# A change to a kernel

A Trainium2 kernel in raw Bass. Each change is traced through the code before it is run; then its result is given, and at the end why.

## The inputs

From the reference program:

~~~python
D_MODEL = 1024
BATCH = 1
SEQ = 1024
DEPTH = 2
GRID_W = 64
CTX_LEN = 256
ROPE_THETA = 10000.0
Q_BLOCK = 128
EPS = 1e-6
HALF_WIDTH = D_MODEL // 2
A_HEAD_DIM = 64
A_HEADS = HALF_WIDTH // A_HEAD_DIM
A_KV_HEADS = 2
A_WIDTH = A_HEADS * A_HEAD_DIM
A_KV_WIDTH = A_KV_HEADS * A_HEAD_DIM
B_HEAD_DIM = 128
B_HEADS = HALF_WIDTH // B_HEAD_DIM
B_WIDTH = B_HEADS * B_HEAD_DIM
B_CONV = 3
B_CHUNK = 128
IN_EVEN = A_WIDTH + 2 * A_KV_WIDTH + 4 * B_WIDTH + 4 * B_HEADS
MIX_EVEN = A_WIDTH + B_WIDTH
C_HEAD_DIM = 64
C_V_DIM = 2 * C_HEAD_DIM
C_HEADS = HALF_WIDTH // C_V_DIM
C_WIDTH = C_HEADS * C_V_DIM
D_HEADS = 4
D_Q_LORA = 256
D_KV_LORA = 128
D_NOPE = 64
D_ROPE = 32
D_V_DIM = HALF_WIDTH // D_HEADS
D_WIDTH = D_HEADS * D_V_DIM
IN_ODD = 3 * C_WIDTH + D_Q_LORA + D_KV_LORA + D_ROPE
MIX_ODD = C_WIDTH + D_WIDTH
N_EXPERTS = 32
N_GROUPS = 4
TOP_K = 2
D_EXPERT = 512
MOE_BLOCK = 128
kernel_name = "hybrid_gqa_mlstm_diffattn_mla_moe_prefix_dit"
~~~

The reference program's inputs, by name, type and shape:

~~~text
x: float32 [1, 1024, 1024]
c: float32 [1, 1024]
ctx: float32 [1, 256, 1024]
c_ctx: float32 [1024]
w_ada: float32 [2, 1024, 6144]
b_ada: float32 [2, 6144]
g_mix: float32 [2, 1024]
g_ffn: float32 [2, 1024]
e_w_in: float32 [1, 1024, 2832]
e_w_out: float32 [1, 1024, 1024]
e_g_q: float32 [1, 64]
e_g_k: float32 [1, 64]
e_conv_w: float32 [1, 3, 1024]
e_conv_b: float32 [1, 1024]
e_b_gates: float32 [1, 16]
e_g_h: float32 [1, 512]
o_w_in: float32 [1, 1024, 1952]
o_w_out: float32 [1, 1024, 1024]
o_g_qc: float32 [1, 64]
o_g_kc: float32 [1, 64]
o_lam: float32 [1, 4, 64]
o_g_sub: float32 [1, 128]
o_g_cq: float32 [1, 256]
o_w_uq: float32 [1, 256, 384]
o_g_ckv: float32 [1, 128]
o_w_ukv: float32 [1, 128, 768]
o_g_qd: float32 [1, 96]
o_g_kd: float32 [1, 96]
w_router: float32 [1024, 32]
b_router: float32 [32]
w1: float32 [2, 32, 1024, 512]
w3: float32 [2, 32, 1024, 512]
w2: float32 [2, 32, 512, 1024]
~~~

## The kernel

This version passes the check below. Parts that the changes do not touch are left out, as marked.

~~~python
import math
from contextlib import ExitStack
import numpy as np
import concourse.bass as bass
from concourse import mybir
F32 = mybir.dt.float32
I32 = mybir.dt.int32
U32 = mybir.dt.uint32
F32R = mybir.dt.float32r
ALU = mybir.AluOpType
ACT = mybir.ActivationFunctionType
AX = mybir.AxisListType
P = 128
D = 1024
KD = D // P
SEQ, CTX = 1024, 256
T = SEQ + CTX
NT, NTC = T // P, CTX // P
NTL = NT - NTC
# ... lines 20 to 22 left out
AH, AD, AKV = 8, 64, 2
BH, BD = 4, 128
AW, AKW, BW = AH * AD, AKV * AD, BH * BD
IN_EVEN = AW + 2 * AKW + 4 * BW + 4 * BH
# ... lines 27 to 32 left out
NE, NG, DE = 32, 4, 512
# ... lines 34 to 42 left out
FIXED = 2
# ... lines 44 to 49 left out
class Count:
# ... lines 51 to 59 left out
    def turn(self, i, per):
        if i is None:
            return
        self.start = self.base + self.k if not hasattr(self, "start") or self.start is None else self.start
        self.base, self.k, self.per = self.start + i * per, 0, per
    def turned(self, turns):
        assert self.k == self.per, (self.k, self.per)
        self.base, self.k, self.start = self.start + turns * self.per, 0, None
# ... lines 68 to 71 left out
def rstd(dve, c, out, v, s1, s2):
    def own():
        dve.wait_ge(*c.now())
    def weighed(to, y):
        if v.shape[1] == 1:
            dve.tensor_scalar(to, y, y, v, ALU.mult, ALU.mult).then_inc(*c.up())
        else:
            dve.tensor_tensor(to, y, y, ALU.mult).then_inc(*c.up())
            own()
            dve.tensor_tensor(to, to, v, ALU.mult).then_inc(*c.up())
# ... lines 82 to 99 left out
EARLY = 2 * D // 512
# ... lines 101 to 114 left out
def ada_load(eng, A, q, dst, done):
    layer, col = q // (NCHUNK // 2), q % (NCHUNK // 2) * 512
    eng.dma_start(dst, A["w_ada"][layer, :, col:col + 512].rearrange("(k p) n -> p k n", p=P)).then_inc(done, 16)
# ... lines 118 to 123 left out
W_QKV, W_GATES, W_Z, W_V = 0, AW + 2 * AKW, AW + 2 * AKW + 4 * BH, AW + 2 * AKW + 4 * BH + 2 * BW
W_COLUMNS = ((W_QKV, (0, AW + 2 * AKW), 0), (W_GATES, (IN_EVEN - 4 * BH, IN_EVEN), 0),
             (W_V, (AW + 2 * AKW + 2 * BW, IN_EVEN - 4 * BH), 1), (W_Z, (AW + 2 * AKW, AW + 2 * AKW + 2 * BW), 2))
def modulation(nc, g, A, L):
    with nc.cleanup_on_exit():
        last = nc.alloc_sbuf_tensor("wa_last", [P, KD * 512], F32)
# ... lines 130 to 141 left out
        turned, tanh_done, silu_done, picked = (nc.alloc_semaphore(n) for n in ("turned", "tanh_done", "silu_done", "picked"))
        x_sq = nc.alloc_semaphore("mod_x_sq")
        mod_mm, row_out, mod_turned = (nc.alloc_semaphore("mod_" + n) for n in ("mm", "row_out", "turned"))
        c = Count(nc, "dve_step")
        with nc.Block() as block:
# ... lines 147 to 160 left out
            def _(pe):
# ... lines 162 to 164 left out
                pe.transpose(ps_cols[:, 128:128 + COLS_B], rows_b[:, :], g.ident[0:COLS_B, 0:COLS_B]).then_inc(turned, 1)
                pe.wait_ge(silu_done, 1)
                pe.wait_ge(picked, 1)
                def turn(q):
                    pe.wait_ge(row_out, q + 1)
                    ada_turn(pe, L, ps_mt, 4 * q, mrow[:, q % 2, :], mod_turned)
                for q in range(EARLY):
# ... lines 172 to 175 left out
                    if q:
                        turn(q - 1)
                turn(EARLY - 1)
# ... lines 179 to 199 left out
            def _(dve):
                dve.memset(L.cs[:, :, :], 0.0).then_inc(*c.up())
                dve.wait_ge(turned, 1)
# ... lines 203 to 243 left out
def rope_pairs(dve, c, S, x3, out3, cos, sin):
    a, b = S.ra[:, 0:x3.shape[1], 0:cos.shape[2]], S.rb[:, 0:x3.shape[1], 0:cos.shape[2]]
    for first, second, op, at in ((cos, sin, ALU.subtract, 0), (sin, cos, ALU.add, 1)):
        dve.wait_ge(*c.now())
        dve.tensor_tensor(a, x3[:, :, 0::2], first, ALU.mult).then_inc(*c.up())
# ... lines 249 to 252 left out
def walk_tiles(eng, tile, c=None, per=0):
    tile(0, 0)
    tile(0, 1)
    with eng.Fori(0, PAIRS - 2) as j:
        if c:
            c.turn(j, per)
        tile(j + 1, 0)
        tile(j + 1, 1)
    if c:
        c.turned(PAIRS - 2)
    tile(PAIRS - 1, 0)
    tile(PAIRS - 1, 1)
def place_of(i, h):
    final = isinstance(i, int) and i == PAIRS - 1
    first = isinstance(i, int) and i == 0 and h == 0
    return first, final, final and h == 1, (i, 0) if h else (i - 1, 1), (i + 1, 0) if h else (i, 1)
def is_tile(i, h, n):
    return isinstance(i, int) and i * 2 + h == n
def modulation_of(g, layer, i, h, k):
    kind = 1 if isinstance(i, int) and i == 0 else 0
    return g.gain[:, layer, 0, k:k + 1, kind], g.mod[:, layer * 48 + V_SH1 * KD + k:layer * 48 + V_SH1 * KD + k + 1, kind]
def even_project(nc, g, A, L):
    QK = AW + AKW
    Z0, V0 = W_Z, W_V
    with nc.cleanup_on_exit():
# ... lines 278 to 296 left out
        def s(name):
            return nc.alloc_semaphore("ep_" + name)
# ... lines 299 to 314 left out
        with nc.Block() as block:
            @block.sync
            def _(sp):
# ... lines 318 to 342 left out
                assert (2 * SUMMED - 1) // 3 + 1 == NTL - 1
# ... lines 344 to 357 left out
            def _(pe):
                pe.sem_inc(qt_done, 1)
                def transposes(i, h):
                    pe.wait_ge(xh_ready, i * 2 + h + 1)
                    if not isinstance(i, int) or i > 0:
# ... lines 363 to 391 left out
                def turn_qk(i, h):
# ... lines 393 to 395 left out
                    to = h
                    if place_of(i, h)[2]:
                        to = 0
# ... lines 399 to 403 left out
                    for j in range(4):
                        pe.transpose(ps_ab[:, to, 0, j * P:(j + 1) * P], qkr[:, j * P:(j + 1) * P], g.ident)
                    pe.transpose(ps_ab[:, to, 1, 0:P], qkr[:, AW:AW + P], g.ident).then_inc(qt_done, 1)
                def tile(i, h):
                    first, final, last, before, after = place_of(i, h)
                    rows(i, h, (0, 1))
                    if not first:
# ... lines 411 to 424 left out
            def _(act):
                act.sem_inc(r_act, 3)
                def squares(i, h):
                    act.wait_ge(x_in[h], i * 16 + 16)
                    if not isinstance(i, int) or i > 0:
# ... lines 430 to 433 left out
                def modulate(i, h):
                    act.wait_ge(t_done, i * 4 + 2 * h + 2)
                    for k in range(8):
                        gain, shift = modulation_of(g, 0, i, h, k)
                        m = act.activation(hT[:, h, k, :], ps_ab[:, h, k // 4, (k % 4) * P:(k % 4 + 1) * P], ACT.Identity, scale=gain, bias=shift)
# ... lines 439 to 453 left out
                def channels_out(i, h, halves=(0, 1)):
# ... lines 455 to 457 left out
                    for half in halves:
                        act.wait_ge(z_done, i * 4 + 2 * h + half + 1)
                        for cc in range(4 * half, 4 * half + 4):
                            m = act.activation(L.zT[:, cc, bass.ds(i * 256 + h * P, P)], ps_ab[:, h, half, (cc % 4) * P:(cc % 4) * P + P], ACT.Identity,
                                               scale=L.halfw[:, cc + 8:cc + 9], bias=L.halfw[:, cc + 24:cc + 25])
# ... lines 463 to 478 left out
                act.sem_inc(vo_out, 16)
                act.sem_inc(qk_ready, 1)
                def tile(i, h):
                    first, final, last, before, after = place_of(i, h)
                    rows_out(i, h)
                    if not first:
# ... lines 485 to 499 left out
                act.sem_inc(x_sq, 2)
# ... lines 501 to 506 left out
            def _(dve):
                dve.sem_inc(r_dve, 1)
# ... lines 509 to 514 left out
                def rows_out(i, h):
# ... lines 516 to 518 left out
                    dve.tensor_tensor(L.gates[:, bass.ds(i * 2 + h, 1), :], ps_r[:, 1, 2 * AKW:2 * AKW + 4 * BH].unsqueeze(1),
                                      g.bc["e_b_gates"].unsqueeze(1), ALU.add).then_inc(r_dve, 1)
                def norm_rope(i, h):
# ... lines 522 to 532 left out
                    dve.sem_inc(qk_ready, 1)
# ... lines 534 to 562 left out
                def summed(u):
# ... lines 564 to 567 left out
                    for k in range(4 * half, 4 * half + 4):
                        for kind in range(2):
                            by, to = L.cs[:, k, kind:kind + 1], acc[n % 2][kind]
                            if k == 0:
                                m = dve.tensor_scalar(to, slabs[:, k, :], by, None, ALU.mult)
                            else:
                                dve.wait_ge(*c.but(1))
                                m = dve.scalar_tensor_tensor(out=to, in0=slabs[:, k, :], scalar=by, in1=to, op0=ALU.mult, op1=ALU.add)
                            m.then_inc(*c.up())
                    dve.wait_ge(*c.now())
                    dve.sem_inc(slab_used[half], 1)
# ... lines 579 to 581 left out
                def tile(i, h):
                    first, final, last, before, after = place_of(i, h)
# ... lines 584 to 587 left out
                    if not first:
# ... lines 589 to 607 left out
                dve.sem_inc(xh_ready, 2)
# ... lines 609 to 614 left out
def even_mlstm(nc, g, A, L):
    NC = 64
    def s(name):
        return nc.alloc_semaphore("ml_" + name)
    with nc.cleanup_on_exit():
# ... lines 620 to 622 left out
        cur = nc.alloc_sbuf_tensor("ml_cur", [P, 4, 4, BH], F32)
# ... lines 624 to 627 left out
        arena = nc.alloc_sbuf_tensor("ml_arena", [P, 4 * T], F32)
        spare = nc.alloc_sbuf_tensor("ml_spare", [P, 4 * 2 * BH * P], F32)
        bc = [room[:, 2 * n * BH * P:2 * (n + 1) * BH * P].rearrange("p (n f) -> p n f", n=2) for room in (spare, arena) for n in range(2)]
        row_dram = nc.dram_tensor("ml_rows", (2, 2, NC, P), F32, kind="Internal").ap()
        staging = nc.alloc_sbuf_tensor("ml_staging", [P, 4, 4, BH, P], F32)
        qs, ks, qa, tm = (staging[:, :, n, :, :] for n in range(4))
        RAW = (EARLY + SUMMED, LAST[0])
        units = [("whole", q) for q in range(*RAW)] + [("sums", 0, 4), ("sums", 4, 8), ("sums", 8, SUMMED)]
        LATE = len(units)
        VV, HW = 4 * BH * (P + 4), 2 * BH * P
        third = nc.alloc_sbuf_tensor("ml_third", [P, VV + 2 * HW], F32)
        tb = [L.hb[:, 2 * n:2 * n + 2, :].rearrange("p t n -> p (t n)").rearrange("p (a n) -> p a n", n=2 * P) for n in range(2)]
        vv = third[:, 0:VV].rearrange("p (b h e) -> p b h e", b=4, h=BH)
        sw, kg = (third[:, VV + n * HW:VV + (n + 1) * HW].rearrange("p (d h t) -> p d h t", d=2, h=BH) for n in range(2))
        wa = [staging[:, 2 * n:2 * n + 2, :, :, :].rearrange("p a b h t -> p (a b h t)").rearrange("p (k n) -> p k n", n=512) for n in (0, 1)]
        wa.append(arena[:, 0:KD * 512].rearrange("p (k n) -> p k n", n=512))
        wa.append(third[:, 0:KD * 512].rearrange("p (k n) -> p k n", n=512))
        wa.append(spare[:, 2 * 2 * BH * P:2 * 2 * BH * P + KD // 2 * 512].rearrange("p (k n) -> p k n", n=512))
        ARENA, THIRD = 3, 4
        assert LATE == 5
        wt = nc.alloc_sbuf_tensor("ml_wt", [P, 2, BH, P], F32)
        mrow = wt[:, :, :, :].rearrange("p d h t -> p d (h t)")
        C = nc.alloc_sbuf_tensor("ml_C", [P, 2, BH, P + 4], F32)
        dn = nc.alloc_sbuf_tensor("ml_dn", [P, 3, BH], F32)
        ps_s = nc.alloc_psum_tensor("ml_ps_s", [P, 2, 512], F32)
# ... lines 653 to 664 left out
        staged, s_done, k_done, n_done, c_done = s("staged"), s("s_done"), s("k_done"), s("n_done"), s("c_done")
        w_ready, sw_ready, kg_ready, h_out, c_out = (s("w_ready"), s("sw_ready"), s("kg_ready"), s("h_out"),
                                                              s("c_out"))
        def place(ps, h):
            return ps[:, 0, h * 129:(h + 1) * 129] if h < 3 else ps[:, 1, 0:129]
        def sums(d, h):
# ... lines 671 to 685 stand in the diff
                def load(n):
                    unit = units[n]
                    if unit[0] == "sums":
                        _, a, b = unit
# ... lines 690 to 694 left out
                def rows_in(b, step):
                    d, row = b % 2, step * 4 + 4 * (b // 2)
                    for n in range(2):
                        src = row_dram[n, d:d + 1, bass.ds(row, BH), :].rearrange("d r t -> d (r t)")
                        sp.dma_start(bc[b][:, n, :], src.to_broadcast([P, BH * P])).then_inc(loaded[b], 16)
                def values_in(b, tiles):
# ... lines 701 to 707 stand in the diff
                        sp.wait_ge(ada_mm, THIRD)
                        values_in(0, tiles)
                        values_in(1, tiles)
                        sp.wait_ge(ada_mm, ARENA)
                        rows_in(2, step)
                        rows_in(3, step)
                        values_in(2, tiles)
                        values_in(3, tiles)
                    else:
                        for b in range(4):
                            sp.wait_ge(c_done, it * 4 + b + 1)
# ... lines 719 to 725 stand in the diff
                pool.memset(m_row[:, :, :], 0.0).then_inc(blank, 1)
                pool.memset(sel[:, :, :], 0.0).then_inc(blank, 1)
                pool.wait_ge(blank, 3)
                for kind in range(2):
# ... lines 730 to 733 left out
                pool.sem_inc(staged, 20)
                pool.wait_ge(z_out, 2)
                pool.memset(L.hb[:, 0:4, :], 0.0).then_inc(cleared, 1)
                pool.wait_ge(tabs_ready, 1)
                def body(it, step, tiles):
# ... lines 739 to 758 stand in the diff
                def product(n):
                    pe.wait_ge(ada_in[n], 16)
                    if n >= 2:
                        pe.wait_ge(ada_row, n - 1)
# ... lines 763 to 769 left out
                def turn(n):
                    pe.wait_ge(ada_row, n + 1)
                    if units[n][0] == "sums":
                        _, a, b = units[n]
                        each = g.ident[0:32 * (b - a), 0:32 * (b - a)].rearrange("p (j w) -> p j w", w=32)[:, :, 0:2]
                        for m in range(4):
                            at = 8 * a + m * 2 * (b - a)
                            mm = pe.matmul(ps_n[:, 0, at:at + 2 * (b - a)], mrow[0:32 * (b - a), n % 2, m * P:(m + 1) * P], each, start=True, stop=True)
                        mm.then_inc(ada_turned, 1)
                    else:
                        ada_turn(pe, L, ps_n[:, 0, :], 4 * (units[n][1] - EARLY), mrow[:, n % 2, :], ada_turned)
                pe.wait_ge(lf_ready, 1)
                pe.matmul(ps_s[:, 0, 0:NC], g.consts[:, 2 * P:3 * P], lf[:, 0:NC], start=True, stop=True)
                pe.matmul(ps_s[:, 1, 0:NC], g.consts[:, 3 * P:4 * P], lf[:, NC:2 * NC], start=True, stop=True)
# ... lines 784 to 799 left out
                pe.matmul(ps_s[:, 0, 0:P], g.ident[:, P - 1:P].to_broadcast([P, P]), ai_col, start=True, stop=True)
                pe.matmul(ps_s[:, 1, 0:P], g.ident[:, 0:1].to_broadcast([P, P]), ai_col, start=True, stop=True).then_inc(gp, 1)
                for n in range(2, LATE):
                    turn(n - 2)
                    product(n)
                turn(LATE - 2)
# ... lines 806 to 812 stand in the diff
                def keys(u, b):
                    pe.wait_ge(kg_ready, u + 2)
                    for h in range(BH):
                        mm = pe.transpose(ps_k[:, 0, h * P:(h + 1) * P], ks[:, b, h, :], g.ident)
                    mm.then_inc(k_done, 1)
# ... lines 818 to 824 stand in the diff
                        pe.wait_ge(vv_in[b], it * 16 + 16)
                        pe.wait_ge(h_out, u + 1)
                        pe.wait_ge(c_out, u + 3)
                        for h in range(BH):
                            pe.matmul(sums(d, h), sw[:, d, h, :], vv[:, b, h, 0:129], start=True, stop=False)
                            mm = pe.matmul(sums(d, h), qa[:, b, h, :], C[:, d, h, 0:129], start=False, stop=True)
                        mm.then_inc(n_done, 1)
                        if more:
                            keys(u + 1, (b + 1) % 4)
                        pe.wait_ge(kg_ready, u + 3)
                        pe.wait_ge(c_out, u + 4)
                        for h in range(BH):
                            mm = pe.matmul(place(ps_c, h), kg[:, d, h, :], vv[:, b, h, 0:129], start=True, stop=True)
                        mm.then_inc(c_done, 1)
# ... lines 839 to 845 stand in the diff
                act.sem_inc(kg_ready, 2)
                def ada_out(n):
                    act.wait_ge(ada_mm, n + 1)
                    if n >= 2:
                        act.wait_ge(ada_turned, n - 1)
# ... lines 851 to 854 left out
                act.activation(a_col, bcum, ACT.Exp, scale=-1.0).then_inc(gate_exp, 1)
                act.wait_ge(gate_exp, 1)
                act.activation(g_col, a_col, ACT.Ln, bias=g.ones[:, 0:1]).then_inc(gate_ln, 1)
# ... lines 858 to 862 left out
                act.activation(ai_row, mx_row, ACT.Exp, scale=-1.0, bias=m_col[:, 1:2]).then_inc(ga, 1)
                act.activation(g_row, a_row, ACT.Exp, bias=m_col[:, 2:3]).then_inc(ga, 1)
# ... lines 865 to 869 left out
                act.activation(em_col, em_col, ACT.Exp, scale=-1.0).then_inc(ga, 1)
                for n in range(2, LATE):
                    ada_out(n)
                act.wait_ge(tabs_ready, 1)
                act.wait_ge(ada_turned, LATE)
                def body(it, step, tiles):
# ... lines 876 to 891 stand in the diff
                    dve.wait_ge(*c.now())
                def gated(cc):
                    dve.wait_ge(t_out, cc + 1)
                    z = L.zT[:, 4 * cc:4 * cc + 4, T - 2 * P:T]
                    dve.scalar_tensor_tensor(out=z, in0=tb[cc], scalar=1.0, in1=z, op0=ALU.add, op1=ALU.mult).then_inc(z_out, 1)
# ... lines 897 to 899 left out
                for dst, at in ((ig, 0), (dec, 4)):
                    v = [dst[:, d * NC:d * NC + 40].rearrange("p (s h) -> p s h", h=BH) for d in range(2)]
# ... lines 902 to 915 left out
                dve.sem_inc(joined, 1)
# ... lines 917 to 919 left out
                dve.tensor_copy(bcum[:, 0:NC], ps_s[:, 0, 0:NC]).then_inc(*c.up())
                dve.tensor_copy(bcum[:, NC:2 * NC], ps_s[:, 1, 0:NC]).then_inc(*c.up())
# ... lines 922 to 937 left out
                dve.sem_inc(gd, 1)
# ... lines 939 to 947 left out
                dve.sem_inc(gd, 1)
# ... lines 949 to 956 left out
                dve.tensor_copy(dec[:, 0:NC], ps_s[:, 0, 0:NC]).then_inc(*c.up())
                dve.tensor_copy(dec[:, NC:P], ps_s[:, 1, NC:P]).then_inc(*c.up())
                own()
                dve.wait_ge(ga, 3)
                dve.sem_inc(tabs_ready, 1)
                dve.sem_inc(sw_ready, 2)
                dve.sem_inc(n_done, 2)
                dve.sem_inc(h_out, 2)
                dve.sem_inc(c_out, 4)
                dve.wait_ge(ada_turned, LATE)
                for _, a, b in units[2:]:
                    to = slice(4 * (EARLY + a), 4 * (EARLY + b))
                    dve.tensor_tensor(g.mod[:, to, :].rearrange("p (j m) w -> p j m w", m=4), ps_n[:, 0, 8 * a:8 * b].rearrange("p (m j w) -> p j m w", m=4, w=2),
                                      L.ba[:, to].rearrange("p (j m) -> p j m", m=4).unsqueeze(3).to_broadcast([P, b - a, 4, 2]), ALU.add).then_inc(ada_done, 1)
                to = slice(4 * RAW[0], 4 * RAW[1])
                dve.tensor_tensor(g.mod[:, to, :], ps_n[:, 0, 8 * SUMMED:8 * (RAW[1] - EARLY)].rearrange("p (a w) -> p a w", w=2),
                                  L.ba[:, to].unsqueeze(2).to_broadcast([P, to.stop - to.start, 2]), ALU.add).then_inc(ada_done, 1)
                own()
                dve.wait_ge(ada_done, 4)
                for layer, n in ((0, 1), (1, 0)):
                    ada_gain(dve, g, layer, n).then_inc(*c.up())
                dve.memset(vv[:, :, :, P:P + 4], 1.0).then_inc(*c.up())
# ... lines 979 to 995 stand in the diff
                        three = three.rearrange("p (h e) -> p h e", e=129)[:, :, 128]
                        for to, of in ((slice(0, 3), three), (slice(3, 4), fourth)):
                            dve.scalar_tensor_tensor(out=dn[:, 0, to], in0=of, scalar=-1.0, in1=cur[:, b, 2, to], op0=ALU.mult, op1=ALU.max).then_inc(*c.up())
                        own()
                        for to, of in ((slice(0, 3), three), (slice(3, 4), fourth)):
                            dve.scalar_tensor_tensor(out=dn[:, 2, to], in0=of, scalar=1.0, in1=dn[:, 0, to], op0=ALU.mult, op1=ALU.max).then_inc(*c.up())
                        own()
                        dve.reciprocal(dn[:, 1, :], dn[:, 2, :]).then_inc(*c.up())
                        own()
                        for h in range(BH):
                            o = L.hb[:, bass.ds(tile, 1), h * P:(h + 1) * P]
                            w = dve.scalar_tensor_tensor(out=o, in0=sums(d, h)[:, 0:P].unsqueeze(1), scalar=dn[:, 1, h:h + 1], in1=o, op0=ALU.mult, op1=ALU.add)
                        w.then_inc(h_out, 1)
                        dve.wait_ge(c_done, u + 5)
                        for h in range(BH):
# ... lines 1011 to 1020 stand in the diff
    pairs = [(t, j) for t in tiles for j in range(NJ)]
    ntiles = lambda t: NTC if t < NTC else NT
    SCALE = AD ** -0.5
    def chunks_of(t):
        keys = ntiles(t) * P
# ... lines 1026 to 1052 left out
    def s(name):
        return nc.alloc_semaphore("ea_" + name)
    with nc.cleanup_on_exit():
# ... lines 1056 to 1058 left out
        mins = nc.alloc_sbuf_tensor("ea_mins", [P, 3, AKV, 4], F32)
        sums = nc.alloc_sbuf_tensor("ea_sums", [P, 2, AH], F32)
# ... lines 1061 to 1064 left out
        ps_s = nc.alloc_psum_tensor("ea_ps_s", [P, 2, AKV, 512], F32)
# ... lines 1066 to 1068 left out
        s_done, s_out, m_ready, e_done = s("s_done"), s("s_out"), s("m_ready"), s("e_done")
# ... lines 1070 to 1072 left out
        def turned(eng, group):
            who, value = turn_of[group]
            eng.wait_ge(t_act if who == "act" else t_dve, value)
# ... lines 1076 to 1078 left out
        with nc.Block() as block:
# ... lines 1080 to 1095 left out
            def _(pool):
                for n, (j, k) in enumerate(slabs):
                    pool.wait_ge(slab_in[n % 4], 16 * (n // 4 + 1))
                    w = pool.tensor_scalar(slab[:, n % 4, :], slab[:, n % 4, :], g.cs[:, k, 0:1], None, ALU.mult)
                    if k == 0:
                        w.then_inc(slab_added, 1)
                        pool.sem_inc(slab_scaled, 1)
# ... lines 1103 to 1108 left out
            def _(pe):
                def scores(n, ci):
# ... lines 1111 to 1115 left out
                    for kv in range(AKV):
                        rows = slice(AD * kv, AD * kv + AD)
                        pe.matmul(ps_s[:, k % 2, kv, 0:b - a], L.qT[rows, j, t * P:(t + 1) * P], L.kT[rows, a:b],
                                  start=True, stop=True).then_inc(s_done, 1)
                def turn(n, i):
                    t, j = pairs[n]
                    group = group_of[n, i]
                    if i == 0:
                        pe.wait_ge(e_done, 2 * n + 2)
                    if group >= BANKS:
                        turned(pe, group - BANKS)
                    for m in range(4):
                        kt, kv = 2 * i + m // 2, m % 2
                        mm = pe.transpose(ps_t[:, group % BANKS, m * P:(m + 1) * P], sx[n % 3][:, kv, kt * P:(kt + 1) * P], g.ident)
                    mm.then_inc(t_done, 1)
                def spread(t):
                    group = r_group[t]
                    pe.wait_ge(inv_ready, t + 1)
                    turned(pe, group - BANKS)
# ... lines 1135 to 1154 left out
                for n, (t, j) in enumerate(pairs):
# ... lines 1156 to 1159 left out
                    for i in range(min(groups, FIRST)):
                        turn(n, i)
# ... lines 1162 to 1168 left out
                    for i in range(FIRST, groups):
                        turn(n, i)
# ... lines 1171 to 1174 left out
            def _(act):
                def exps(n):
# ... lines 1177 to 1180 left out
                    for kv in range(AKV):
                        act.wait_ge(m_ready, 2 * n + kv + 1)
                        act.activation(sx[n % 3][:, kv, 0:keys], sx[n % 3][:, kv, 0:keys], ACT.Exp, scale=-1.0,
                                       bias=mins[:, n % 3, kv, 3:4], accum_out=sums[:, t % 2, kv * NJ + j:kv * NJ + j + 1]).then_inc(e_done, 1)
# ... lines 1185 to 1212 left out
            def _(dve):
                def own():
                    dve.wait_ge(*c.now())
                def scores_out(n, ci):
# ... lines 1217 to 1221 left out
                    for kv in range(AKV):
                        dve.wait_ge(s_done, 2 * k + kv + 1)
                        dve.tensor_scalar(sx[n % 3][:, kv, a:b], ps_s[:, k % 2, kv, 0:b - a], -SCALE, BIG, ALU.mult, ALU.min,
# ... lines 1225 to 1269 left out
def mix_out(nc, g, A, layer, M, R):
    tag = f"mo{layer}_"
    HW = 512
    def s(name):
        return nc.alloc_semaphore(tag + name)
# ... lines 1275 to 1281 left out
    NH = 1 if M.turned else 2
    with nc.cleanup_on_exit():
# ... lines 1284 to 1296 left out
        sums = nc.alloc_sbuf_tensor(tag + "sums", [P, len(M.late), 512], F32) if M.late else None
# ... lines 1298 to 1319 left out
        with nc.Block() as block:
            @block.sync
            def _(sp):
                if M.gate is not None:
                    sp.dma_start(M.gate[:, 0:2, :], M.gate_rows[:, 0:2, :]).then_inc(gate_in[0], 16)
                for n in range(4):
                    if M.turned and n < 2:
# ... lines 1327 to 1354 left out
            def _(pool):
                def own():
                    pool.wait_ge(*pc.now())
                for n, (tile, kind) in enumerate(tiles):
                    pool.wait_ge(stats, 1 + sum(n >= a for a, _ in groups[1:]))
# ... lines 1360 to 1364 left out
                    last = pool.tensor_tensor(r3, r3, M.gain, ALU.mult)
                    if M.gate is not None:
# ... lines 1367 to 1370 left out
                        last = pool.tensor_tensor(r, r, M.gate[:, n, :], ALU.mult)
                    last.then_inc(normed, 1)
            @block.tensor
            def _(pe):
# ... lines 1375 to 1394 left out
                def out(n):
                    if n:
                        pe.wait_ge(o_free, n)
                    for half in range(2):
                        for k in range(KD):
                            if half == 0 and k % 4 == 0 and (k or not M.turned):
                                pe.wait_ge(c_act, NH * n + NH - 1 + k // 4)
                            if n == 0 and half == 0 and k % 2 == 0:
                                pe.wait_ge(w_in[k // 2], 32 if M.turned and k < 4 else 16)
                            row = M.turned(tiles[n][0], k) if M.turned and k < 4 else cT[:, n % 2, k, :]
# ... lines 1405 to 1514 left out
            def _(dve):
# ... lines 1516 to 1518 left out
                for a, b in groups:
# ... lines 1520 to 1529 left out
                    dve.sem_inc(stats, 1)
# ... lines 1531 to 1568 left out
def even_mix(g, A, L):
    M = Shared()
    M.sections = [(1, 0, 1), (NTL // 2, NTC, 0)]
    M.w_out = A["e_w_out"][0]
    M.x_rows = lambda t: g.x_dram[t * P:(t + 1) * P, :]
    M.x_from = lambda t: A["ctx"][0, t * P:(t + 1) * P, :] if t < NTC else A["x"][0, (t - NTC) * P:(t - NTC + 1) * P, :]
    M.heads, M.rows = BH, L.hb[:, :, :]
# ... lines 1576 to 1579 left out
    M.turned = lambda t, k: L.catT[:, k, t * P:(t + 1) * P]
# ... lines 1581 to 1594 left out
def odd_front(nc, g, A, L, R):
# ... lines 1596 to 1599 left out
    lat = lambda n: n >= NTC
    lats = lambda n: max(0, n - NTC)
    def s(name):
        return nc.alloc_semaphore("of_" + name)
    with nc.cleanup_on_exit():
# ... lines 1605 to 1616 left out
        qk2 = nc.alloc_sbuf_tensor("of_qk2", [P, 2 * DH, DK], F32)
        qkr2 = nc.alloc_sbuf_tensor("of_qkr2", [P, 2 * DH, P], F32)
# ... lines 1619 to 1637 left out
        with nc.Block() as block:
            @block.sync
            def _(sp):
# ... lines 1641 to 1654 left out
                for n in range(NT + 1):
# ... lines 1656 to 1660 left out
                    if n == 1:
                        sp.wait_ge(x_new, NTC)
# ... lines 1663 to 1667 left out
                sp.wait_ge(x_st, 16 * NTL)
# ... lines 1669 to 1767 left out
            def _(act):
# ... lines 1769 to 1776 left out
                def modulate(n):
# ... lines 1778 to 1781 left out
                    for k in range(KD if n else KD // 2):
                        m = act.activation(hT[:, n % 2, k, :], ps_a[:, k // 4, (k % 4) * P:(k % 4 + 1) * P], ACT.Identity,
                                           scale=g.gain[:, 1, 0, k:k + 1, kind], bias=g.mod[:, 48 + V_SH1 * KD + k:48 + V_SH1 * KD + k + 1, kind])
# ... lines 1785 to 1814 left out
                def turned_qk(n):
                    act.wait_ge(qt_done, n + 1)
                    if lat(n):
                        act.copy(L.qcT[:, :, (n - NTC) * P:(n - NTC + 1) * P], ps_a[:, 0, :].rearrange("p (a n) -> p a n", n=P))
                    act.copy(L.kcT[:, :, n * P:(n + 1) * P], ps_a[:, 1, :].rearrange("p (a n) -> p a n", n=P)).then_inc(qt_out, 1)
                def turned_lat(n):
                    act.wait_ge(lt_done, n + 1)
                    if lat(n):
                        act.copy(L.qdT[:, :, (n - NTC) * P:(n - NTC + 1) * P], ps_x[:, 0, :].rearrange("p (a n) -> p a n", n=P))
# ... lines 1824 to 1856 left out
                act.activation(e12[:, :], e12[:, :], ACT.Exp).then_inc(lam_exp, 1)
# ... lines 1858 to 1880 left out
            def _(dve):
# ... lines 1882 to 1884 left out
                def combine_tile(n):
                    dve.wait_ge(y_scaled, n + 1)
                    if n in (0, NTC):
# ... lines 1888 to 1927 left out
                def rope(n, src, dst, width, at):
# ... lines 1929 to 1932 left out
                    for first, second, op, to in ((cos, sin, ALU.subtract, 0), (sin, cos, ALU.add, 1)):
                        own()
                        dve.tensor_tensor(a, src[:, :, 0::2], first, ALU.mult).then_inc(*c.up())
                        dve.tensor_tensor(b, src[:, :, 1::2], second, ALU.mult).then_inc(*c.up())
                        own()
                        dve.tensor_tensor(dst[:, :, to::2], a, b, op).then_inc(*c.up())
                def heads_out(n):
# ... lines 1940 to 1946 left out
                    to = x3 if lat(n) else r3
                    for gain, at in (("o_g_qc", 0), ("o_g_kc", NHQ)):
                        if at >= part.start:
                            dve.tensor_tensor(to[:, at:at + NHQ, :], x3[:, at:at + NHQ, :], L.gain[gain].unsqueeze(1).to_broadcast([P, NHQ, CD]), ALU.mult).then_inc(*c.up())
# ... lines 1951 to 1953 left out
                    dve.sem_inc(qkr_ready, 1)
                def latent_heads_out(n):
# ... lines 1956 to 1960 left out
                    for gain, at in (("o_g_qd", 0), ("o_g_kd", DH)):
                        if at >= part.start:
                            gn = L.gain[gain].unsqueeze(1).to_broadcast([P, DH, DK])
                            dve.tensor_tensor(qkr2[:, at:at + DH, 0:DN], qk2[:, at:at + DH, 0:DN], gn[:, :, 0:DN], ALU.mult).then_inc(*c.up())
                            to = qk2 if lat(n) else qkr2
                            dve.tensor_tensor(to[:, at:at + DH, DN:DK], qk2[:, at:at + DH, DN:DK], gn[:, :, DN:DK], ALU.mult).then_inc(*c.up())
# ... lines 1967 to 1969 left out
                    dve.sem_inc(lr_ready, 1)
# ... lines 1971 to 1998 left out
def odd_attend(nc, g, A, L):
    units = [(t, kind, i) for t in range(NTL) for kind, i in
# ... lines 2001 to 2004 left out
    NC, NG_ = len(CHUNKS), len(GROUPS)
# ... lines 2006 to 2013 left out
    def s(name):
        return nc.alloc_semaphore("oa_" + name)
    with nc.cleanup_on_exit():
        sx, pT = L.sx, L.pT
        mins = nc.alloc_sbuf_tensor("oa_mins", [P, 3, 2, 4], F32)
        sums = nc.alloc_sbuf_tensor("oa_sums", [P, 3, 2], F32)
        inv = nc.alloc_sbuf_tensor("oa_inv", [P, 3, 4], F32)
        ps_s = nc.alloc_psum_tensor("oa_ps_s", [P, 2, 2, 512], F32)
# ... lines 2022 to 2024 left out
        s_done, s_out, m_ready, e_done, mixed = s("s_done"), s("s_out"), s("m_ready"), s("e_done"), s("mixed")
        t_done, t_out, o_done, o_out = s("t_done"), s("t_out"), s("o_done"), s("o_out")
        vc_in, vd_in = s("vc_in"), s("vd_in")
        with nc.Block() as block:
# ... lines 2029 to 2035 left out
            def _(pe):
                def scores(n, ci):
# ... lines 2038 to 2041 left out
                    for part in range(2):
# ... lines 2043 to 2047 left out
                        pe.matmul(ps_s[:, k % 2, part, 0:b - a], q, keys, start=True, stop=True).then_inc(s_done, 1)
                def turn(J, gi):
                    n, m = jobs[J]
                    group = NG_ * J + gi
                    if gi == 0:
                        if units[n][1] == "diff":
                            pe.wait_ge(mixed, mixes[n])
                        else:
                            pe.wait_ge(e_done, 2 * n + m + 1)
                    if group > 1:
                        pe.wait_ge(t_out, group - 1)
                    for at, kt in enumerate(GROUPS[gi]):
                        mm = pe.transpose(ps_t[:, group % 2, at * P:(at + 1) * P], sx[:, n % 3, m, kt * P:(kt + 1) * P], g.ident)
                    mm.then_inc(t_done, 1)
# ... lines 2062 to 2079 left out
                for n in range(N):
                    turns = [(J, gi) for J in jobs_in(n) for gi in range(NG_)]
                    late = [(J, gi) for J in jobs_in(n - 1) for gi in range(NG_)] if n else []
                    for at in range(max(len(turns), len(late))):
# ... lines 2084 to 2086 left out
                        if at < len(turns):
                            turn(*turns[at])
# ... lines 2089 to 2094 left out
            def _(act):
                def exp(n, part):
                    act.wait_ge(m_ready, 2 * n + part + 1)
                    act.activation(sx[:, n % 3, part, :], sx[:, n % 3, part, :], ACT.Exp, scale=-1.0,
                                   bias=mins[:, n % 3, part, 3:4], accum_out=sums[:, n % 3, part:part + 1]).then_inc(e_done, 1)
# ... lines 2100 to 2107 left out
                for n in range(N):
                    turns = [(J, gi) for J in jobs_in(n) for gi in range(NG_)]
                    for at, (J, gi) in enumerate(turns):
# ... lines 2111 to 2114 left out
            def _(dve):
                def own():
                    dve.wait_ge(*c.now())
                def scores_out(n, ci):
# ... lines 2119 to 2121 left out
                    for part in range(2):
                        dve.wait_ge(s_done, 2 * k + part + 1)
                        dve.tensor_scalar(sx[:, n % 3, part, a:b], ps_s[:, k % 2, part, 0:b - a], -SCALE[units[n][1]], BIG, ALU.mult, ALU.min,
# ... lines 2125 to 2167 left out
def odd_mix(g, A, L):
    M = Shared()
    M.sections = [(NTL // 2, 0, 0)]
# ... lines 2171 to 2177 left out
    M.turned = None
# ... lines 2179 to 2181 left out
def route(nc, g, A, layer, R, nt, early, block):
# ... lines 2183 to 2186 left out
    def s(name):
        return nc.alloc_semaphore(tag + name)
# ... lines 2189 to 2199 left out
    rounds, first = sb("rounds", NE), sb("first", NE)
# ... lines 2201 to 2251 left out
    def _(dve):
# ... lines 2253 to 2304 left out
        dve.sem_inc(ranked, 1)
# ... lines 2306 to 2318 left out
        dve.tensor_tensor(first[:, :], ends[:, :], rounds[:, :], ALU.subtract).then_inc(*c.up())
        own()
        dve.scalar_tensor_tensor(out=diag[0:NE, :], in0=first[0:NE, :], scalar=float(UNIT), in1=choose[0:NE, :], op0=ALU.mult, op1=ALU.mult).then_inc(*c.up())
# ... lines 2322 to 2325 left out
        dve.scalar_tensor_tensor(out=first[:, :], in0=number[:, :], scalar=-2.0, in1=first[:, :], op0=ALU.mult, op1=ALU.add).then_inc(*c.up())
        own()
        dve.scalar_tensor_tensor(out=first[:, :], in0=first[:, :], scalar=64.0, in1=rounds[:, :], op0=ALU.mult, op1=ALU.add).then_inc(*c.up())
        own()
        dve.tensor_scalar(R.table[:, 0:NE], first[:, :], -1.0, None, ALU.add).then_inc(*c.up())
        dve.tensor_copy(R.table[:, NE:NE + 1], ends[:, NE - 1:NE]).then_inc(*c.up())
        own()
        dve.sem_inc(R.tabled, 1)
# ... lines 2334 to 2375 left out
def experts(nc, g, A, layer, M, R, block):
    tag = f"ex{layer}_"
    def s(name):
        return nc.alloc_semaphore(tag + name)
# ... lines 2380 to 2393 left out
    def total_rounds(eng):
        return eng.value_load(R.table[0:1, NE:NE + 1], min_val=2 * NE, max_val=MAXB)
    def inside(v, low, high):
        return nc.s_assert_within(v, low, high, skip_runtime_bounds_check_because="MAXB rounds at most, two at least for an expert")
    def span_of(eng, u):
        entry = eng.value_load(R.table[0:1, u:u + 1], min_val=1, max_val=64 * 256 - 1)
        return inside(entry // 64, 0, MAXB - 2 * NE) + 2 * u, inside(entry % 64, 1, T // UNIT)
    @block.sync
    def _(sp):
        for u in range(3, NE):
            e = expert_of(sp, R, u)
            for c in range(CHUNKS):
# ... lines 2406 to 2410 left out
                if chunk == 0 or (of, chunk) == (0, 0):
                    start, more = span_of(sp, of)
                    last = start + more
                sp.wait_ge(w_used, last * CHUNKS + (3, 3, 5, 5, 12, 13)[chunk])
                load_chunk(sp, A, layer, R, e, u, c)
        if layer:
            start, more = span_of(sp, NE - 3)
            sp.wait_ge(w_used, (start + more) * CHUNKS + 3)
            for n in range(NTL):
                sp.dma_start(R.x_left(n), M.x_rows(n)).then_inc(R.x_in, 16)
        else:
            start, more = span_of(sp, NE - 3)
            sp.wait_ge(w_used, (start + more) * CHUNKS + 13)
# ... lines 2424 to 2426 left out
    def _(pool):
        def gather(gb, at):
            pool.tensor_copy(idx[:, at:at + 1], R.list[:, bass.ds(gb, 1)]).then_inc(idx_done, 1)
            pool.wait_ge(idx_done, gb + 1)
            pool.sem_inc(idx_seen, 1)
# ... lines 2432 to 2434 left out
        def take_rows(i, at):
            pool.wait_ge(gathered[at], i * 16 + 16)
            pool.wait_ge(x_turned, i * AHEAD + (at + 1))
            pool.sem_inc(xs_free, 1)
            pool.tensor_copy(xs, xg[:, at * 256:(at + 1) * 256]).then_inc(x_ready, 1)
            pool.wait_ge(x_ready, i * AHEAD + (at + 1))
        pool.sem_inc(x_turned, 1)
# ... lines 2442 to 2453 left out
        with pool.Fori(1, fours) as i:
            for at in range(AHEAD):
                take_rows(i, at)
                gather(nc.s_assert_within(i * AHEAD + (AHEAD + at), 2 * AHEAD, LISTW - 1, skip_runtime_bounds_check_because="rounds more than there are, which nothing reads"), at)
        for at in range(AHEAD):
            pool.wait_ge(gathered[at], fours * 16 + 16)
        pool.sem_inc(idx_seen, 1)
    @block.tensor
    def _(pe):
        pe.sem_inc(y_out, 1)
# ... lines 2464 to 2496 left out
        pe.sem_inc(w_used, 2)
        for u in range(NE):
            start, more = span_of(pe, u)
# ... lines 2500 to 2509 left out
        for reached in (x_turned, up_done, y_done):
            pe.sem_inc(reached, AHEAD)
    @block.scalar
    def _(act):
        act.sem_inc(th_used, 1)
        for b in range(AHEAD):
            act.sem_inc(y_st[b], 16)
# ... lines 2517 to 2541 left out
        act.sem_inc(written, 1)
    @block.vector
    def _(dve):
        dve.sem_inc(h_ready, 1)
# ... lines 2546 to 2569 left out
        dve.sem_inc(th_used, AHEAD)
def combine(nc, g, A, M, R, block):
    def s(name):
        return nc.alloc_semaphore("cb_" + name)
# ... lines 2574 to 2583 left out
    def _(sp):
# ... lines 2585 to 2587 left out
        sp.wait_ge(x_st, 16 * NTL)
    @block.gpsimd
    def _(pool):
# ... lines 2591 to 2594 left out
        pool.sem_inc(R.stored, 1)
# ... lines 2596 to 2627 left out
    def _(dve):
        dve.wait_ge(row_out, 1)
        dve.wait_ge(R.x_in, 16 * NTL)
# ... lines 2631 to 2641 left out
def ffn(nc, g, A, layer, M, R, nt, upto):
    with nc.cleanup_on_exit():
        with nc.cleanup_on_exit():
            R.list = nc.alloc_sbuf_tensor(f"list{layer}", [P, LISTW], I32)
# ... lines 2646 to 2665 left out
def build(nc, A, out, upto=99, only=None):
# ... lines 2667 to 2674 left out
    g.cs = nc.alloc_sbuf_tensor("cs", [P, KD, 32], F32)
# ... lines 2676 to 2780 left out
def constants():
# ... lines 2782 to 2785 left out
    turned = list(range(FIXED)) + [r for r in spread if r >= FIXED]
# ... lines 2787 to 2817 left out
~~~

## The check

Each version is built for the chip and then run in the instruction-level simulator with its race detector on. The run must end, and the outputs must be finite and agree with the reference within bounds. A version can fail by a data race, a semaphore race, a deadlock, NaN or inf, wrong values, a read of memory that it has not written, or a refusal by the build. The simulator fills memory that was never written with NaN and refuses most reads of bytes that still belong to an earlier tile. The race detector takes semaphore waits and drains, with what follows from them, as order. Queue order serves between TensorE's matmuls and transposes, except in the row-tile case below; on another engine it does not order a compute instruction's write after an earlier compute instruction's read, whatever the distance. It also counts as data races, when nothing orders them, two engines on one PSUM bank and 32-partition quadrant, reads included; two matmuls from different row tiles of one tiling mode into one bank and quadrant; and two Pool instructions in which different Q7 cores both read or both write the same 16 partitions, the cores being counted from each operand's start partition. A wait on an engine's compute instruction covers its earlier compute instructions. Most reads of SBUF or PSUM bytes last written under another tensor's name are refused, padding included.

## Change 1, to the kernel above

~~~diff
--- before.py
+++ after.py
@@ -671,15 +671,21 @@
             if d == 0:
                 return place(ps_n, h)
             return ps_s[:, 1, h * 129:(h + 1) * 129] if h < 3 else ps_k[:, 1, 0:129]
-        def turns(eng, body):
-            body(0, 0, lambda par: (par, 1 - par))
-            with eng.Fori(0, NTL // 2) as i:
-                body(i + 1, i * 2 + 2, lambda par: (i * 2 + 2 + par, i * (-2) + 9 - par))
-        def turns_to_last(eng, body):
-            body(0, 0, lambda par: (par, 1 - par))
-            with eng.Fori(0, NTL // 2 - 1) as i:
-                body(i + 1, i * 2 + 2, lambda par: (i * 2 + 2 + par, i * (-2) + 9 - par))
-            body(NTL // 2, NTL, lambda par: (NTL + par, NTC + 1 - par))
+        def tiles_of(it):
+            return lambda par: (it * 2 + par, (NTC - 1 if it == 0 else NT + 1 - 2 * it) - par)
+        def turns(body):
+            for it in range(NTL // 2 + 1):
+                body(it, it * 2, tiles_of(it))
+        first, slot_of = {}, {}
+        for u in range(2 * NT):
+            tile = tiles_of(u // 4)(u % 4 // 2)[u % 2]
+            if tile not in slot_of:
+                first[u] = len(slot_of)
+                slot_of[tile] = len(slot_of)
+        seen = lambda u: sum(n < u for n in first)
+        rooms = [(arena, 2 * 2 * BH * P + n * BH * P) for n in range(6)] + [(spare, 2 * 2 * BH * P + n * BH * P) for n in range(4)]
+        kept_at = lambda tile: rooms[slot_of[tile]][0][:, rooms[slot_of[tile]][1]:rooms[slot_of[tile]][1] + BH * P]
+        kept = s("kept")
         with nc.Block() as block:
             @block.sync
             def _(sp):
@@ -701,7 +707,7 @@
                     tok = tiles(b // 2)[b % 2] * P
                     sp.dma_start(vv[:, b, :, 0:P], g.vo_dram[bass.ds(tok, P), 0:BW].rearrange("p (h e) -> p h e", e=P)).then_inc(vv_in[b], 16)
                 def body(it, step, tiles):
-                    if isinstance(it, int):
+                    if it == 0:
                         sp.wait_ge(rows_out, 32)
                         rows_in(0, step)
                         rows_in(1, step)
@@ -719,7 +725,7 @@
                             sp.wait_ge(staged, (it * 4 + b) * 5 + 5)
                             rows_in(b, step)
                             values_in(b, tiles)
-                turns(sp, body)
+                turns(body)
             @block.gpsimd
             def _(pool):
                 pool.memset(tab[:, 2:11, :], 0.0).then_inc(blank, 1)
@@ -739,20 +745,23 @@
                     for par in range(2):
                         for d in range(2):
                             b, tile = 2 * par + d, tiles(par)[d]
-                            if isinstance(it, int) and it == 0 and b in (0, 2):
+                            if it == 0 and b in (0, 2):
                                 pool.wait_ge(ada_mm, (1, 2)[b // 2])
                             pool.wait_ge(c_done, it * 4 + b + 1)
                             pool.wait_ge(w_ready, it * 4 + b + 1)
                             pool.wait_ge(c_out, it * 4 + b + 1)
                             pool.tensor_copy(cur[:, b, :, :], cols4[:, :, bass.ds(step * 4 + 4 * par + d * NC, BH)]).then_inc(staged, 1)
                             q = L.zT[:, 0:4, bass.ds(tile * P, P)]
-                            pool.tensor_copy(qs[:, b, :, :], q).then_inc(staged, 1)
+                            if it * 4 + b in first:
+                                pool.tensor_copy(qs[:, b, :, :], q).then_inc(staged, 1)
+                            else:
+                                pool.sem_inc(staged, 1)
                             pool.tensor_copy(ks[:, b, :, :], L.zT[:, 4:8, bass.ds(tile * P, P)]).then_inc(staged, 1)
                             pool.wait_ge(loaded[b], it * 32 + 32)
                             pool.tensor_tensor(tm[:, b, :, :], g.consts[:, (4 + d) * P:(5 + d) * P].unsqueeze(1).to_broadcast([P, BH, P]),
                                                bc[b][:, 0, :].rearrange("p (h t) -> p h t", t=P), ALU.subtract).then_inc(staged, 1)
                             pool.tensor_tensor(qa[:, b, :, :], q, bc[b][:, 1, :].rearrange("p (h t) -> p h t", t=P), ALU.mult).then_inc(staged, 1)
-                turns(pool, body)
+                turns(body)
             @block.tensor
             def _(pe):
                 pe.sem_inc(c_done, 4)
@@ -806,7 +815,11 @@
                 turn(LATE - 1)
                 def scores(u, b):
                     pe.wait_ge(staged, u * 5 + 25)
+                    if u not in first:
+                        return
                     pe.wait_ge(sw_ready, u + 2)
+                    if first[u]:
+                        pe.wait_ge(kept, first[u])
                     for h in range(BH):
                         mm = pe.matmul(ps_s[:, 0, h * P:(h + 1) * P], ks[:, b, h, :], qs[:, b, h, :], start=True, stop=True)
                     mm.then_inc(s_done, 1)
@@ -818,7 +831,7 @@
                 def body(it, step, tiles):
                     for b in range(4):
                         d, u = b % 2, it * 4 + b
-                        more = b < 3 or not isinstance(it, int) or it < NTL // 2
+                        more = u + 1 < 2 * NT
                         if more:
                             scores(u + 1, (b + 1) % 4)
                         pe.wait_ge(sw_ready, u + 3)
@@ -839,7 +852,7 @@
                 scores(0, 0)
                 keys(0, 0)
                 pe.wait_ge(ada_done, 4)
-                turns_to_last(pe, body)
+                turns(body)
             @block.scalar
             def _(act):
                 act.sem_inc(w_ready, 4)
@@ -876,16 +889,19 @@
                     for b in range(4):
                         d, u = b % 2, it * 4 + b
                         act.wait_ge(staged, u * 5 + 25)
-                        act.wait_ge(sw_ready, u + 1)
+                        act.wait_ge(sw_ready, u + (1 if u in first else 2))
+                        if u not in first:
+                            act.wait_ge(kept, seen(u))
+                        to = wt[:, d, :, :] if u in first else ps_s[:, 0, :].rearrange("p (h t) -> p h t", t=P)
                         for h in range(BH):
-                            w = act.activation(wt[:, d, h, :], tm[:, b, h, :], ACT.Exp, bias=cur[:, b, 0, h:h + 1])
+                            w = act.activation(to[:, h, :], tm[:, b, h, :], ACT.Exp, bias=cur[:, b, 0, h:h + 1])
                         w.then_inc(w_ready, 1)
                         act.wait_ge(k_done, u + 1)
                         act.wait_ge(c_done, u + 3)
                         for h in range(BH):
                             w = act.activation(kg[:, d, h, :], ps_k[:, 0, h * P:(h + 1) * P], ACT.Copy, scale=cur[:, b, 1, h:h + 1])
                         w.then_inc(kg_ready, 1)
-                turns(act, body)
+                turns(body)
             @block.vector
             def _(dve):
                 def own():
@@ -979,17 +995,23 @@
                 own()
                 dve.wait_ge(cleared, 3)
                 def weigh(u, d):
-                    dve.wait_ge(s_done, u + 1)
-                    dve.wait_ge(w_ready, u + 5)
-                    dve.wait_ge(n_done, u + 1)
-                    dve.tensor_tensor(sw[:, d, :, :], ps_s[:, 0, :].rearrange("p (h t) -> p h t", t=P), wt[:, d, :, :], ALU.mult).then_inc(sw_ready, 1)
+                    place_kept = kept_at(tiles_of(u // 4)(u % 4 // 2)[d])
+                    if u in first:
+                        dve.wait_ge(s_done, first[u] + 1)
+                        dve.wait_ge(w_ready, u + 5)
+                        dve.wait_ge(n_done, u + 1)
+                        dve.tensor_tensor(sw[:, d, :, :], ps_s[:, 0, :].rearrange("p (h t) -> p h t", t=P), wt[:, d, :, :], ALU.mult).then_inc(sw_ready, 1)
+                        dve.tensor_copy(place_kept, ps_s[:, 0, :]).then_inc(kept, 1)
+                    else:
+                        dve.wait_ge(w_ready, u + 5)
+                        dve.wait_ge(n_done, u + 1)
+                        dve.wait_ge(kept, seen(u))
+                        dve.tensor_tensor(sw[:, d, :, :], ps_s[:, 0, :].rearrange("p (h t) -> p h t", t=P), place_kept.rearrange("p (h t) -> p h t", t=P), ALU.mult).then_inc(sw_ready, 1)
                 def body(it, step, tiles):
-                    if not isinstance(it, int):
-                        c.turn(it - 1, 4 * 5)
                     for b in range(4):
                         d, u = b % 2, it * 4 + b
                         tile = tiles(b // 2)[d]
-                        if b < 3 or not isinstance(it, int) or it < NTL // 2:
+                        if u + 1 < 2 * NT:
                             weigh(u + 1, 1 - d)
                         dve.wait_ge(n_done, u + 3)
                         three, fourth = (ps_n[:, 0, 0:387], ps_n[:, 1, 128:129]) if d == 0 else (ps_s[:, 1, 0:387], ps_k[:, 1, 128:129])
@@ -1011,10 +1033,8 @@
                             w = dve.scalar_tensor_tensor(out=C[:, d, h, 0:129], in0=C[:, d, h, 0:129], scalar=cur[:, b, 3, h:h + 1],
                                                          in1=place(ps_c, h), op0=ALU.mult, op1=ALU.add)
                         w.then_inc(c_out, 1)
-                    if not isinstance(it, int):
-                        c.turned(NTL // 2 - 1)
                 weigh(0, 0)
-                turns_to_last(dve, body)
+                turns(body)
 def even_attend(nc, g, A, L):
     NJ = AH // AKV
     tiles = list(range(NT))
~~~

### Trace

1. The hunks, in order.
- Tile helpers: `turns` becomes a Python loop of `NTL // 2 + 1` = 5 trips. New names are `tiles_of`, `first`, `slot_of`, `seen`, `rooms` (in arena and spare), `kept_at`, and semaphore `kept`.
- sync: `if it == 0`, and `turns(body)`.
- gpsimd: the `qs` copy is made only for units in `first`; otherwise `pool.sem_inc(staged, 1)`.
- tensor `scores`: it returns early for repeated tiles and gains a wait on `kept`.
- tensor `body`: `more = u + 1 < 2 * NT`, and all trips go through `turns`.
- scalar: for repeats the exponentials go to `ps_s[:, 0, :]`, with waits `sw_ready >= u+2` and `kept`.
- vector `weigh`: a first visit copies the raw scores to SBUF; a repeat multiplies the kept copy by PSUM. `s_done` is counted by `first[u]`.
- vector `body`: `c.turn` and `c.turned` go.

2. Tile order. NT=10, NTC=2, NTL=8. `tiles_of(0)` gives (par, 1-par). `tiles_of(1)` gives (2+par, 9-par), where the old loop at i=0 gave the same. `tiles_of(4)` gives (8+par, 3-par), equal to the old tail `(NTL + par, NTC + 1 - par)`. Units 0..19 see tiles 0,1,1,0 / 2,9,3,8 / 4,7,5,6 / 6,5,7,4 / 8,3,9,2. So `first` = {0:0, 1:1, 4:2, 5:3, 6:4, 7:5, 8:6, 9:7, 10:8, 11:9}. Units 2, 3 and 12..19 repeat. Ten slots match ten rooms.

3. Do the rooms fit and stay clear of `bc`? Arena slots start at 2048 + 512n, and n=5 ends at 5120 = 4*T. Spare slots cover 2048..4096, the end of 4*2*4*128 = 4096. `bc` takes 0..2048 of each. `wa[2]` (arena 0:4096) and `wa[4]` (spare 2048:4096) overlap rooms, but the vector queue passes `dve.wait_ge(ada_turned, LATE)` first. PE reaches that count only after all products, and each product waited for `ada_in`. Any other view of arena in the omitted allocation lines cannot be seen.

4. Is `kept` counted correctly? scores(4) waits `kept >= 2`; units 0 and 1 have copied. Repeat unit 2: `seen(2)` = 2. Unit 12: `seen(12)` = 10. Each wait equals all copies made by then, and DVE alone increments it.

5. Bank 0 of `ps_s`, units 1 to 4. scores(1) needs `sw_ready >= 3` (2 preset plus weigh(0)) and `kept >= 1`. weigh(1) reads the bank twice. ACT at unit 2 waits `sw_ready >= 4`, so weigh(1) has multiplied, and `kept >= 2`, so its copy is done. ACT writes the bank, and weigh(2) waits `w_ready >= 7` (4 preset plus three units). ACT at unit 3 waits `sw_ready >= 5`. scores(4) waits `sw_ready >= 6`, weigh(3). PE, ACT and DVE alternate on the bank without overlap. Sums for d=1 use bank 1.

6. Operands. `tensor_tensor` on a repeat has one PSUM and one SBUF input, F32 both. ACT writes fp32 to PSUM, which the Trainium skill's PSUM page allows. `kept_at(...)` is [P,512], viewed as [P,4,128]. Read after write of the kept room on DVE passes `dve.wait_ge(kept, seen(u))`. `s_done` for unit 4 is awaited at 3, the third scores group. Legal and matched.

7. Values. Raw scores K·Q of a tile do not depend on direction; the mask comes through `tm`. `gated` changed `L.zT` before the loop only. The product is the same with its factors exchanged.

8. Deadlock? ACT unit u waits at most for weigh(u-1). That is at the head of DVE body(u-2) and needs `n_done >= u`, PE unit u-3, plus ACT's own unit u-1 exponentials. ACT's unit u-1 tail needs keys(u-1), issued by PE in body(u-2) after its sums, which need weigh(u-2). No cycle. At the end, u=19 has neither scores nor keys to prefetch. Removing `c.turn` leaves a plain running count.

9. Does `staged` keep its meaning? Presets give 20 and each unit adds five, so `staged >= u*5 + 25` used to mean five finished engine instructions, each carrying its own increment. On a repeat one of the five is now `pool.sem_inc(staged, 1)`, standing alone on the queue. The Trainium skill's PSUM page says a sequencer-only semaphore operation waits for prior instructions to be dispatched, not completed. The other increments are attached to engine instructions and fire at completion.

10. Run units 1 and 2. Unit 1 issues cur, qs, ks, tm and qa, the last being `tensor_tensor(qa[:, 1, ...])`. Unit 2 then meets `pool.wait_ge(ada_mm, 2)`, `c_done >= 3`, `w_ready >= 3` and `c_out >= 3`. The last three are met by presets of 4, and `ada_mm` concerns PE products made earlier. None waits for a Pool instruction. `tensor_copy(cur[:, 2...])` is dispatched, then `sem_inc(staged, 1)` can execute while qa of unit 1 still runs. The count is 20 + 5 (unit 0) + 4 (cur, qs, ks, tm of unit 1) + 1 = 30, exactly what `scores(1, 1)` and ACT unit 1 await. So either qa(1) or unit 2's stand-alone increment can meet the wait.

11. Is something else closing it? The wait on `loaded[b]` sits after the increment and concerns a DMA. Between units 2 and 3 the thresholds are 4, again presets, so `staged >= 35` has the same ambiguity. For units 12 to 19, `c_done >= u+1` covers PE unit u-4, not the preceding Pool unit. In other places the kernel waits on its own engine before such an increment, for example `dve.wait_ge(*c.now())` before `dve.sem_inc(slab_used[half], 1)`, and `pool.wait_ge(idx_done, gb + 1)` before `pool.sem_inc(idx_seen, 1)`. This one has no such wait. Consumers of the early count include ACT's read of `tm[:, b]`.

12. Can the unit's own earlier copy be skipped likewise? Inside unit 2, the increment may precede cur's completion, but the full count still needs cur. Only borrowing from the next unit is harmful, and step 10 shows it at unit 1.

13. Weighing. The PSUM hand-over, the slots and the arithmetic close. The open fault is the unguarded Pool increment on `staged`, which lets a wait be met by different increments from unit 1 on. A semaphore race is the forecast. The remaining doubt is whether the checker orders a stand-alone increment behind earlier work on its own queue, in which case the version would pass.

Verdict before the run: it fails with a semaphore race (chance of passing: 39 in 100).

### Result

The version failed with a semaphore race.

~~~text
SemaphoreRace: Activation (I-3777) waits for semaphore $134 ml_staged >= 25, which can be met by Pool (I-2925) (incremented it to 20), Pool (I-2933) (incremented it to 21), Pool (I-2934) (incremented it to 22), Pool (I-2935) (incremented it to 23), Pool (I-2937) (incremented it to 24), Pool (I-2938) (incremented it to 25) and also by Pool (I-2925) (incremented it to 20), Pool (I-2933) (incremented it to 21), Pool (I-2934) (incremented it to 22), Pool (I-2935) (incremented it to 23), Pool (I-2937) (incremented it to 24), Pool (I-2953) (incremented it to 32): on hardware the wait may pass after either.
~~~

## Trying a fix

Step 10 found this fault, one unit too late. I-2938 is unit 0's `qa` product, making 25. I-2953 is unit 2's stand-alone `pool.sem_inc(staged, 1)`, making 32. Activation's unit 0 wait can borrow it. Pool must first await its own 5u + 21 increments.

~~~diff
--- before.py
+++ after.py
@@ -756,4 +756,5 @@
                                 pool.tensor_copy(qs[:, b, :, :], q).then_inc(staged, 1)
                             else:
+                                pool.wait_ge(staged, (it * 4 + b) * 5 + 21)
                                 pool.sem_inc(staged, 1)
                             pool.tensor_copy(ks[:, b, :, :], L.zT[:, 4:8, bass.ds(tile * P, P)]).then_inc(staged, 1)
~~~

Unit u reaches 20 + 5u + 1 after its `cur` copy, so the new wait needs every earlier increment, and the stand-alone one follows it. All ten repeats pass this line. The wait concerns only Pool work already issued, so it adds no deadlock. The remaining risk is a second fault behind the first: an unseen view of `arena` over the kept rooms, or the hand-over of bank 0 of `ps_s`, though its printed waits close. Chance of passing: 84 in 100.

The patched version passed the check.

The run confirms the patch under the checker; the patched version was not run on a chip. The patch cures the fault: each stand-alone increment now follows the completion of every Pool increment before it. It gives up an overlap: on the ten repeats the later Pool steps are issued only after the unit's own `cur` copy has finished. The pass also leaves no fault in the doubted rooms of `arena` or in bank 0 of `ps_s` for the check to report.

## Why change 1 failed

The deciding rule is the one on the Trainium skill's PSUM page: an increment that only the sequencer executes follows the dispatch of earlier instructions, not their completion. The run shows the checker applying the same to Pool.

Before the change each of a unit's five increments rode on a Pool compute instruction, so the count could rise only through completions. By the page's rule a chip could also read `tm` early; this was not run.

The trace in hindsight. The forecast was right. Steps 9 and 10 decided it, and both hold: the stand-alone increment waits for dispatch only, and the presets of 4 leave nothing to hold it.

In step 12, "Only borrowing from the next unit is harmful" is false. The reported borrowing spans two units: unit 2's increment stands in for unit 0's `qa`.

Step 13 is false: "from unit 1 on". The race is already there at unit 0's threshold of 25; step 10's 30 for unit 1 is a valid further case.

Step 13's doubt is settled for the checker: it does not order a stand-alone increment behind earlier compute work on its own queue that the engine has not awaited or drained. Step 3 left views of `arena` in omitted lines open; the patched version passes with the same rooms.

To carry over. When a change swaps an increment carried by a compute instruction for a stand-alone `sem_inc`, test it against every wait for that count that it could help to meet, for all earlier units still in flight and not only the neighbouring one. Where such a wait does not count the increment, the increment must be ordered after that wait or after the increments that the wait counted; a wait on the engine's own earlier completions, as in the patch, is one way to get the second.
